# A change to a kernel

A Trainium2 kernel in Tile. Each change is traced through the code before it is run; then its result is given, and at the end why.

## The inputs

From the reference program:

~~~python
D_MODEL = 1024
BATCH = 1
SEQ = 512
DEPTH = 1
CHUNK = 64
GMLP_BLOCK = 128
GMLP_WIDTH = D_MODEL
GMLP_GROUPS = 8
GMLP_GROUP_DIM = GMLP_WIDTH // GMLP_GROUPS
MLSTM_HEADS = 4
MLSTM_HEAD_DIM = 256
MLSTM_WIDTH = MLSTM_HEADS * MLSTM_HEAD_DIM
CONV_K = 4
FFN_DIM = 4 * D_MODEL
EPS = 1e-6
OFF_U = 0
OFF_V = OFF_U + GMLP_WIDTH
OFF_Q = OFF_V + GMLP_WIDTH
OFF_K = OFF_Q + MLSTM_WIDTH
OFF_MV = OFF_K + MLSTM_WIDTH
OFF_O = OFF_MV + MLSTM_WIDTH
OFF_I = OFF_O + MLSTM_WIDTH
OFF_F = OFF_I + MLSTM_HEADS
OFF_GA = OFF_F + MLSTM_HEADS
OFF_GB = OFF_GA + D_MODEL
IN_COLS = OFF_GB + D_MODEL
_first_inputs = first_inputs
_narrow_inputs = first_inputs
DEPTH_2 = 2
HEAD_DIM = 64
A_HEADS = 4
DILATED_PATTERNS = ((128, 1), (512, 4), (2048, 16))
WIN_BLOCK = 64
B_HEADS = 8
MLA_Q_LORA = 384
MLA_KV_LORA = 256
MLA_NOPE = 64
MLA_ROPE = 32
MLA_V = 64
ROPE_THETA = 10000.0
C_HEADS = 4
DIFF_QK = 32
DIFF_V = 64
D_FF = 2816
QUERY_BLOCK = 128
NEG_INF = -1e30
def setup_inputs(seed=0):
    out = dict(first_inputs(seed))
    for name, value in second_inputs(seed + 1).items():
        if name != "x":
            out[name + "_2"] = value
    return out
def setup_inputs(seed=0):
    import zlib
    import numpy as np
    out = dict(_drawn_inputs(seed))
    spreads = {}
    factors = {'conv_b': 6.487,
     'ffn1_norm_2': 8.0,
     'mix_norm_2': 8.0,
     'mla_q_norm_2': 8.0,
     'mla_w_uq_2': 5.788,
     'mla_kv_norm_2': 8.0,
     'diff_lambda_q1_2': 8.0,
     'diff_lambda_k1_2': 8.0,
     'diff_lambda_q2_2': 8.0,
     'diff_lambda_k2_2': 8.0,
     'diff_head_norm_2': 41.789,
     'ffn2_norm_2': 8.0,
     'final_norm_2': 8.061}
    for name, (base, spread) in spreads.items():
        noise = np.random.default_rng([zlib.crc32(name.encode()), seed]).standard_normal(out[name].shape)
        drawn = base * np.exp(spread * noise) if base else spread * noise
        out[name] = __import__('jax').numpy.asarray(drawn.astype(out[name].dtype))
    for name, factor in factors.items():
        out[name] = (out[name] * factor).astype(out[name].dtype)
    return out
~~~

## The kernel

This version passes the check below. Parts that the changes do not touch are left out, as marked.

~~~python
import math
from contextlib import ExitStack
import numpy as np
import concourse.bass as bass
import concourse.tile as tile
from concourse import mybir
from concourse._compat import with_exitstack
F32 = mybir.dt.float32
F32R = mybir.dt.float32r
I32 = mybir.dt.int32
AF = mybir.ActivationFunctionType
ALU = mybir.AluOpType
AX = mybir.AxisListType
PSUM = bass.MemoryType.PSUM
P = 128
T = 512
NT = 4
D = 1024
KT = 8
EPS = 1e-6
NEG = -1e30
PRIO = 0
SLOT = 1032
CYCLE = 1 / 2400.0
# ... lines 25 to 27 left out
PAR = {}
_n = 0
for _name, _w in [
    ("norm1", 8), ("norm2", 8), ("final1", 8), ("ffn1n0", 8), ("ffn1n1", 8), ("mixn0", 8), ("mixn1", 8),
    ("ffn2n0", 8), ("ffn2n1", 8), ("final2", 8), ("bada", 48), ("convw", 64), ("convb", 16), ("hng", 8),
    ("qn0", 3), ("qn1", 3), ("kvn0", 2), ("kvn1", 2), ("dhn0", 1), ("dhn1", 1), ("gbi", 1), ("gbf", 1),
    ("lam0", 128), ("lam1", 128),
]:
    PAR[_name] = (_n, _n + _w)
    _n += _w
NPAR = _n
CST = {}
_n = 0
for _name, _w in [("ident", 128), ("selp", 512), ("mrot", 128), ("g", 896), ("bones", 2), ("inv", 1), ("ph", 1),
                  ("p2h", 1), ("p2l", 1)]:
    CST[_name] = (_n, _n + _w)
    _n += _w
NCST = _n
FM1 = []
for _h in range(4):
    FM1 += [("q", 2 * _h), ("q", 2 * _h + 1), ("k", 2 * _h), ("k", 2 * _h + 1)]
    if _h:
        FM1 += [("o", 2 * _h), ("o", 2 * _h + 1), ("gb", 2 * _h), ("gb", 2 * _h + 1)]
for _g in range(8):
    FM1 += [("u", _g), ("ga", _g)]
FM1_AT = {k: i for i, k in enumerate(FM1)}
FM2 = ["aq0", "aq1", "ak0", "ak1", "cq0", "cq1", "cq2", "ckv0", "ckv1", "kpe", "dq0", "dq1", "dk0", "dk1"]
FM2_AT = {k: i for i, k in enumerate(FM2)}
TWO_PI = 2.0 * math.pi
CW1 = 6.28125
CW2 = float(np.float32(np.frombuffer(np.uint32(
    np.frombuffer(np.float32(TWO_PI - CW1).tobytes(), np.uint32)[0] & 0xFFFFF000).tobytes(), np.float32)[0]))
CW3 = float(np.float32(TWO_PI - CW1 - CW2))
MAGIC = 12582912.0
MIX_ORDER = [6, 7, 0, 1, 2, 3, 4, 5]
HEADS = "d0 d1 a0 a1 d2 d3 a2 a3 m0 m1 m2 m3 m4 m5 m6 m7"
PIECE = {"d": 2.5, "a": 2.5, "m": 0.4}
LAG = 2
EARLY = 4
POOL2 = (True, True, False, 8)
JOBS = "vd dq0 dk0 dq1 aq0 ak0 va dk1 aq1 ak1 cq0 cq1 cq2 ckv0 ckv1 kr vb qk0 qk1 qk2 qk3"
WBUFS = (3, 3, 2)
SLOTS = 29
POOL1 = ('q',)
ORDERED = {"start": ("PE","DVE"), "rest": ("PE",), "gmlp": (), "heads": (), "mix": ("PE",), "ffn": ("PE",)}
NORM_ACT = (1, 3)
CHAIN = (4.0, 4.0, 3.0, 4.0)
LAM_INIT = [0.8 - 0.6 * math.exp(-0.3 * l) for l in range(2)]
SLOPES = [2.0 ** (-(i + 1)) for i in range(8)]
class Chain:
    def __init__(self, net, gen):
        self.net, self.gen, self.at, self.done = net, gen, net.t, False
        net.chains.append(self)
        self.run()
    def run(self):
        while not self.done and self.at <= self.net.t:
            self.step()
    def step(self):
        try:
            self.at = self.net.t + next(self.gen)
        except StopIteration:
            self.done = True
            self.net.chains.remove(self)
    def finish(self):
        while not self.done:
            self.step()
def drain(gen):
    while True:
        try:
            next(gen)
        except StopIteration as e:
            return e.value
class Net:
    def __init__(self, ctx, tc, a, dbg=None):
        self.tc, self.nc, self.a, self.dbg = tc, tc.nc, a, dbg or {}
        nc = self.nc
        pool = lambda name, bufs, **k: ctx.enter_context(tc.tile_pool(name=name, bufs=bufs, **k))
        self.cp = pool("const", 1)
        self.wp = pool("weights", 3)
        self.big = pool("big", SLOTS)
        self.tp = pool("tmp", 7)
        self.sp = pool("small", 4)
        self.ps = pool("psum", 1, space=PSUM)
        self.psb = {"g": 3, "s": 2, "t": 2, "v": 1}
        self.small = "t"
        self.t, self.chains = 0.0, []
        cst = self.cp.tile([P, NCST], F32, name="cst")
        par = self.cp.tile([P, NPAR], F32, name="par")
        self.cst, self.parp = cst, par
        self.x = self.cp.tile([P, KT, T], F32, name="x")
        nc.sync.dma_start(out=par, in_=a["par"])
        self.ones = self.cp.tile([P, 2], F32, name="ones")
        nc.gpsimd.memset(self.ones, 1.0)
        self.mhalf = self.cp.tile([P, 8], F32, name="mhalf")
        nc.gpsimd.memset(self.mhalf, -0.5)
    def par(self, name, i=0, n=1):
        s = PAR[name][0] + i
        return self.parp[:, s:s + n]
    def c(self, name):
        s, e = CST[name]
        return self.cst[:, s:e]
    def slot(self, name, dt=F32R):
        return self.big.tile([P, SLOT], dt, name=name, tag="slot")
    def tmp(self, name, dt=F32, n=T):
        t = self.tp.tile([P, T], dt, name=name, tag="tmp")
        return t if n == T else t[:, :n]
    def tiny(self, name, n=8, tag=None, bufs=None):
        return self.sp.tile([P, n], F32, name=name, tag=tag or f"tiny{n}", **({"bufs": bufs} if bufs else {}))
    def spend(self, us):
        self.t += us
        for c in list(self.chains):
            c.run()
    def in_order(self, phase):
        return self.tc.manual_schedule(engines={getattr(mybir.EngineType, e) for e in ORDERED[phase]}) if ORDERED[phase] else ExitStack()
    def bank(self, tag, name):
        tag = self.small if tag == "small" else tag
        return self.ps.tile([P, T], F32, name=name, tag=tag, bufs=self.psb[tag])
    def split(self, hi, lo, src, pool=False):
        self.nc.scalar.activation(hi, src, AF.Copy)
        (self.nc.gpsimd if pool else self.nc.vector).tensor_tensor(lo, src, hi.bitcast(F32), op=ALU.subtract)
    def split_scaled(self, hi, lo, src, col):
        self.nc.scalar.activation(hi, src, AF.Copy, scale=col)
        self.nc.vector.scalar_tensor_tensor(lo, src, col, hi.bitcast(F32), op0=ALU.mult, op1=ALU.subtract)
    def weights(self, src, nk, n, pool=False):
        nc = self.nc
        f = nk * n
        with self.tc.high_priority(offset=PRIO):
            lo = self.wp.tile([P, 1024], F32R, name="wlo", tag="wlo", bufs=WBUFS[0])
            hi = self.wp.tile([P, 1024], F32R, name="whi", tag="whi", bufs=WBUFS[1])
            raw = self.wp.tile([P, 1024], F32, name="wraw", tag="wraw", bufs=WBUFS[2])
            self.last_load = nc.sync.dma_start(out=raw[:, :f], in_=src[:, :f])
            nc.scalar.activation(hi[:, :f], raw[:, :f], AF.Copy)
            (nc.gpsimd if pool else nc.vector).tensor_tensor(lo[:, :f], raw[:, :f], hi[:, :f].bitcast(F32), op=ALU.subtract)
        return (hi[:, :f].rearrange("p (k n) -> p k n", k=nk), lo[:, :f].rearrange("p (k n) -> p k n", k=nk))
    def mm3(self, out, ah, al, bh, bl, start, stop):
        mm = self.nc.tensor.matmul
        mm(out, ah, bh, start=start, stop=False)
        mm(out, ah, bl, start=False, stop=False)
        mm(out, al, bh, start=False, stop=stop)
    def g_gemm(self, out, w, act, k0=0, start=True, stop=True, cols=slice(None)):
        wh, wl = w
        nk = wh.shape[1]
        for k in range(nk):
            xh, xl = act[k0 + k]
            self.mm3(out, wh[:, k, cols], wl[:, k, cols], xh, xl, start and k == 0, stop and k == nk - 1)
            self.spend(3 * T * CYCLE)
            yield
    def gemm_fm(self, *args, **k):
        drain(self.g_gemm(*args, **k))
    def act_slots(self, name, nk):
        out = []
        for i in range(nk):
            s = self.slot(f"{name}{i}")[:, :1024].rearrange("p (s t) -> p s t", s=2)
            out.append((s[:, 0], s[:, 1]))
        return out
    def wide(self, name, n, dt=F32R):
        out = []
        for i in range((n + 1) // 2):
            s = self.slot(f"{name}{i}", dt)[:, :1024].rearrange("p (s t) -> p s t", s=2)
            out += [s[:, 0], s[:, 1]]
        return out[:n]
    def split_mod(self, hi, lo, src, rb, scale, shift):
        nc = self.nc
        t = self.tmp("xr")
        nc.vector.scalar_tensor_tensor(t, src, scale, rb, op0=ALU.mult, op1=ALU.mult)
        nc.scalar.activation(hi, t, AF.Identity, bias=shift)
        nc.vector.scalar_tensor_tensor(lo, t, shift, hi.bitcast(F32), op0=ALU.add, op1=ALU.subtract)
    def g_rsqrt(self, ss, scale, n, tag=None, eps=EPS):
        nc = self.nc
        ms, y, t = self.tiny("ms"), self.tiny("y", tag=tag), self.tiny("t")
        ms, y, t = ms[:, :n], y[:, :n], t[:, :n]
        nc.vector.tensor_scalar(ms, ss, scale, eps, op0=ALU.mult, op1=ALU.add)
        nc.gpsimd.tensor_tensor(y, ms, self.mhalf[:, :n], op=ALU.pow)
        yield 1.6
        nc.vector.tensor_tensor(t, y, y, op=ALU.mult)
        nc.vector.tensor_tensor(t, t, ms, op=ALU.mult)
        nc.vector.tensor_scalar(t, t, -0.5, 1.5, op0=ALU.mult, op1=ALU.add)
        nc.vector.tensor_tensor(y, y, t, op=ALU.mult)
        return y
    def rsqrt(self, *args, **k):
        return drain(self.g_rsqrt(*args, **k))
    def tok_sum(self, acc, rows=P, what=None, n=1):
        ps = self.bank("small", "toksum")
        what = self.ones[:, 0:1] if what is None else what
        for j in range(NT):
            self.nc.tensor.matmul(ps[:, j * n:(j + 1) * n], acc[:rows, j * P:(j + 1) * P], what[:rows], start=True, stop=True)
        return ps[:, :NT * n]
    def g_bcast(self, f8, name, out=None):
        nc = self.nc
        pt = self.bank("small", "bc_t")
        nc.tensor.transpose(pt[:8, :P], f8, self.c("ident"))
        ft = self.sp.tile([8, P], F32, name="bc_f", tag="bc_f", bufs=2)
        nc.vector.tensor_copy(ft, pt[:8, :P])
        yield 0.6
        pb = self.bank("small", "bc_b")
        sel = self.c("selp")
        for j in range(NT):
            nc.tensor.matmul(pb[:, j * P:(j + 1) * P], sel[:8, j * P:(j + 1) * P], ft, start=True, stop=True)
        self.t += 1.4
        yield 0.2
        if out is None:
            out = self.sp.tile([P, T], F32, name=name, tag="rb", bufs=3)
        nc.scalar.activation(out, pb, AF.Copy)
        return out
    def g_bcast4(self, r, name, **k):
        f8 = self.tiny("f8")
        for h in range(2):
            self.nc.vector.tensor_copy(f8[:, 4 * h:4 * h + 4], r)
        yield 1.2
        return (yield from self.g_bcast(f8, name, **k))
    def bcast4(self, *args, **k):
        return drain(self.g_bcast4(*args, **k))
    def sq_acc(self, acc, src, first, scale=None):
        nc = self.nc
        if first:
            nc.scalar.activation(acc, src, AF.Square, **({"scale": scale} if scale is not None else {}))
            return
        t = self.tmp("sq")
        nc.scalar.activation(t, src, AF.Square, **({"scale": scale} if scale is not None else {}))
        nc.vector.tensor_tensor(acc, acc, t, op=ALU.add)
    def acc(self, name):
        return self.sp.tile([P, T], F32, name=name, tag="acc", bufs=2)
    def start(self):
        nc, a = self.nc, self.a
        x = self.x
        self.cb = self.slot("cb", F32)[:, :1024]
        nc.sync.dma_start(out=self.cb, in_=a["c"])
        nc.scalar.activation(self.cb, self.cb, AF.Silu)
        for i in range(4):
            nc.sync.dma_start(out=x[:, 2 * i:2 * i + 2], in_=a["x"][:, i * 1024:(i + 1) * 1024].rearrange("p (k t) -> p k t", k=2))
        nc.sync.dma_start(out=self.cst[:, :640], in_=a["cst"][:, :640])
        self.raw = self.cp.tile([P, 48], F32, name="modraw")
        self.mod = self.cp.tile([P, 48], F32, name="mod")
        acc = self.acc("acc0")
        for k in range(KT):
            self.sq_acc(acc, x[:, k], k == 0)
        b1 = self.tiny("b1", 8)
        nc.vector.tensor_scalar(b1, self.par("bada", 8, 8), 1.0, None, op0=ALU.add)
        xs = self.act_slots("xn", KT)
        outs = [self.bank("g", "slab0"), self.bank("g", "slab1"), self.bank("g", "slab2"), self.bank("s", "slab3"), self.bank("s", "slab4")]
        slab = lambda k: self.weights(a["w1s"][k], 5, P, pool=True)
        aw, ww, sc1 = {}, {}, {}
        def load(k):
            if k < KT:
                aw[k] = [self.ada_load(t) for t in (k, 8 + k)]
        def modulation(k):
            self.ada_row(k, aw[k][0], False)
            yield
            self.ada_row(8 + k, aw[k][1], False)
            sc1[k] = self.tiny("sc1", 1, bufs=4)
            nc.vector.tensor_scalar(self.mod[:, k:k + 1], self.raw[:, k:k + 1], self.par("bada", k), None, op0=ALU.add)
            nc.vector.tensor_scalar(sc1[k], self.raw[:, 8 + k:9 + k], b1[:, k:k + 1], self.par("norm1", k), op0=ALU.add, op1=ALU.mult)
        for k in range(2):
            load(k)
# ... lines 282 to 288 left out
        for k in range(KT):
            (xh, xl), shift, t = xs[k], self.mod[:, k:k + 1], self.tmp("xr")
            nc.vector.scalar_tensor_tensor(t, x[:, k], sc1[k], rb, op0=ALU.mult, op1=ALU.mult)
            nc.scalar.activation(xh, t, AF.Identity, bias=shift)
            ahead = iter(())
            if k + 2 < KT:
# ... lines 295 to 297 left out
                next(ahead)
            nc.vector.scalar_tensor_tensor(xl, t, shift, xh.bitcast(F32), op0=ALU.add, op1=ALU.subtract)
            drain(ahead)
            wh, wl = ww[k]
            for i, o in enumerate(outs):
                nc.tensor.matmul(o, wh[:, i], xh, start=k == 0, stop=False)
                nc.tensor.matmul(o, wl[:, i], xh, start=False, stop=False)
            for i, o in enumerate(outs):
                nc.tensor.matmul(o, wh[:, i], xl, start=False, stop=k == KT - 1)
            self.spend(15 * T * CYCLE)
        nc.sync.dma_start(out=self.cst[:, 640:], in_=a["cst"][:, 640:])
        self.xs = xs
        return outs
    def ada_load(self, t):
        s = self.slot("ada", F32)[:, :1024]
        self.nc.sync.dma_start(out=s, in_=self.a["ada"][t])
        return s
    def ada_row(self, t, s, pool):
        nc = self.nc
        o = self.raw[:, t:t + 1]
        if pool:
            nc.gpsimd.tensor_tensor(s, s, self.cb, op=ALU.mult)
            nc.scalar.activation(s, s, AF.Copy, accum_out=o)
        else:
            nc.vector.tensor_tensor_reduce(s, s, self.cb, 1.0, 0.0, op0=ALU.mult, op1=ALU.add, accum_out=o)
    def g_ada(self):
        for t in range(16, 48, 8):
            for i in range(8):
                s = self.ada_load(t + i)
                yield 4.0
                self.ada_row(t + i, s, True)
                yield 4.5
            self.nc.vector.tensor_tensor(self.mod[:, t:t + 8], self.raw[:, t:t + 8], self.par("bada", t, 8), op=ALU.add)
    def g_gates(self, ps):
        nc = self.nc
        raw = self.slot("c1raw", F32)
        nc.sync.dma_start(out=raw[:, :768], in_=self.a["cst1"])
        self.cR = self.slot("cR")
        rows = iter(self.wide("gate", 10, F32))
# ... lines 337 to 345 left out
        nc.vector.tensor_scalar(d, u, -1.0, None, op0=ALU.add)
        nc.vector.tensor_tensor(d, e, d, op=ALU.subtract)
        nc.scalar.activation(e, u, AF.Ln)
        nc.scalar.activation(u, e, AF.Exp, scale=-1.0)
# ... lines 350 to 363 left out
        A = row()
        nc.vector.tensor_tensor_scan(A, mask, cc, 0.0, op0=ALU.add, op1=ALU.max)
        m = u
        nc.vector.tensor_tensor(m, b, A, op=ALU.add)
        pc = self.bank("t", "cols")
        for j in range(NT):
            nc.tensor.transpose(pc[:, 4 * j:4 * j + 4], cc[:, j * P:(j + 1) * P], self.c("ident")[:4, :4])
            nc.tensor.transpose(pc[:, 16 + 4 * j:20 + 4 * j], m[:, j * P:(j + 1) * P], self.c("ident")[:4, :4])
# ... lines 372 to 376 left out
        self.ccol = self.cp.tile([P, 16], F32, name="ccol")
        self.emcol = self.cp.tile([P, 16], F32, name="emcol")
        nc.vector.tensor_copy(self.ccol, pc[:, :16])
        nc.scalar.activation(self.emcol, pc[:, 16:32], AF.Exp, scale=-1.0)
        for j in range(NT):
            R = self.tmp("R")[:4]
# ... lines 383 to 396 left out
    def conv(self, ps, t, hi, lo):
        nc = self.nc
        y = self.tmp("conv")
        w = lambda k: self.par("convw", 16 * k + t)
        nc.scalar.activation(y, ps, AF.Identity, bias=self.par("convb", t), scale=w(3))
        for s in (1, 2, 3):
            nc.vector.scalar_tensor_tensor(y[:, s:], ps[:, :T - s], w(3 - s), y[:, s:], op0=ALU.mult, op1=ALU.add)
        nc.scalar.activation(y, y, AF.Silu)
        self.split(hi, lo, y)
    def fm1(self, key):
        out = self.bank("g", f"{key[0]}{key[1]}")
        self.gemm_fm(out, self.weights(self.a["w1f"][FM1_AT[key]], KT, P, pool=key[0] in POOL1), self.xs)
        return out
# ... lines 410 to 422 left out
    def g_mlstm(self, h, qk, v, gates):
# ... lines 424 to 433 left out
        def decay(J):
            n = T - J * P
            pr = self.bank("v", "decay")
            sel = cR[:36, 2 * P + h * P:2 * P + (h + 1) * P]
            nc.tensor.matmul(pr[:, :P], sel, self.rr[J][:36, J * P:(J + 1) * P], start=True, stop=False)
            nc.tensor.matmul(pr[:, :P], identR, caus, start=False, stop=True)
            if n > P:
                nc.tensor.matmul(pr[:, P:n], sel, self.rr[J][:36, (J + 1) * P:], start=True, stop=True)
            w = self.tmp("w")
            nc.scalar.activation(w[:, :n], pr[:, :n], AF.Exp, bias=self.ccol[:, 4 * J + h:4 * J + h + 1])
            return w
        def scores(J):
            n = T - J * P
            sc = self.bank("s", "msc")
            for k in range(2):
                s = slice(J * P, (J + 1) * P)
                self.mm3(sc[:, :n], ks[k][0][:, s], ks[k][1][:, s], qs[k][0][:, J * P:], qs[k][1][:, J * P:], k == 0, k == 1)
            self.t += 6 * n * CYCLE
            return sc
        def weigh(J, w, sc):
            n = T - J * P
            nc.vector.scalar_tensor_tensor(w[:, :n], sc[:, :n], 1.0 / 16.0, w[:, :n], op0=ALU.mult, op1=ALU.mult)
            s, o = spots[J]
            hi, lo = s[:, o:o + n], s[:, o + n:o + 2 * n]
            self.split(hi, lo, w[:, :n])
            pj.append((hi, lo))
# ... lines 460 to 470 left out
        for I in range(NT):
# ... lines 472 to 480 left out
            bs = self.sp.tile([P, 6], F32, name="bst", tag="bst", bufs=3)
            nc.vector.bn_stats(bs, num[:, I, :256])
            nc.vector.bn_aggr(st[:, I], bs)
        d3 = num[:, :, 256:257].rearrange("p i n -> p (i n)")
# ... lines 485 to 491 left out
        rs = yield from self.g_rsqrt(var, 1.0, NT)
        nc.vector.tensor_tensor(rs, rs, den, op=ALU.mult)
        yield 1.3
        for I in range(NT):
# ... lines 496 to 500 left out
                nc.tensor.transpose(pt[:, I * P:(I + 1) * P], y[:, I, k * P:(k + 1) * P], self.c("ident"))
# ... lines 502 to 505 left out
    def ogate(self, kk, o=None, gb=None):
        nc = self.nc
        nc.scalar.activation(self.yb[kk], self.fm1(("o", kk)) if o is None else o, AF.Sigmoid)
        t = self.tmp("sgb")
        nc.scalar.activation(t, self.fm1(("gb", kk)) if gb is None else gb, AF.Sigmoid)
        nc.vector.tensor_tensor(self.yb[kk], self.yb[kk], t, op=ALU.mult)
    def mv(self, h):
        nc = self.nc
        outs = self.tm_proj(self.a["w1t"][h], "g", "mv", self.xs)
        vh = self.slot("mvh").rearrange("p (j n) -> p j n", j=NT)
        vl = self.slot("mvl")[:, :1024].rearrange("p (j n) -> p j n", j=NT)
        nc.gpsimd.memset(vh[:, :, 256:258].bitcast(F32), 1.0)
        for j in range(NT):
            self.split(vh[:, j, :256], vl[:, j], outs[j])
        return vh, vl
# ... lines 521 to 585 left out
    def g_layernorm(self, v, gain, shift):
        nc = self.nc
        st = self.tiny("gst", 8).rearrange("p (j n) -> p j n", j=NT)
        for j in range(NT):
            bs = self.sp.tile([P, 2, 6], F32, name="gbst", tag="gbst", bufs=2)
# ... lines 591 to 594 left out
        rs = yield from self.g_rsqrt(st[:, :, 1:2].rearrange("p j n -> p (j n)"), 1.0, NT)
# ... lines 596 to 603 left out
    def block1_rest(self, mg):
# ... lines 605 to 609 left out
        shift, sh = mod[:, 24:32], self.sp.tile([P, KT, 2], F32R, name="sh", tag="sh", bufs=1)
# ... lines 611 to 620 left out
        def modulated():
            while norm.rb is None:
                yield 0.5
            for k in range(KT):
                self.split_mod(xs[k][0], xs[k][1], x[:, k], norm.rb, s2[:, k:k + 1], mod[:, 24 + k:25 + k])
                yield 1.3
# ... lines 627 to 632 left out
            def evacuate(i, o, shifted):
                t = self.tmp("relu")
                if shifted is None:
                    nc.scalar.activation(t, o, AF.Relu)
                else:
                    norm.finish()
                    c = self.tiny("ffc", 1, bufs=4)
                    nc.vector.tensor_reduce(c, shifted, axis=AX.X, op=ALU.add)
                    nc.vector.tensor_tensor(t, o, norm.rb, op=ALU.mult)
                    nc.scalar.activation(t, t, AF.Relu, bias=c)
                nc.vector.tensor_tensor(t, t, t, op=ALU.mult)
                self.split(hid[i][0], hid[i][1], t)
# ... lines 645 to 695 left out
    def residual(self, n, o, scale, nx, gain, acc):
        nc, x = self.nc, self.x
        if scale is None:
            nc.vector.tensor_tensor(x[:, n], o, x[:, n], op=ALU.add)
        else:
            nc.vector.scalar_tensor_tensor(x[:, n], o, scale, x[:, n], op0=ALU.mult, op1=ALU.add)
        if nx is not None:
            self.split_scaled(nx[n][0], nx[n][1], x[:, n], self.par(gain, n))
        self.sq_acc(acc, x[:, n], n == 0)
    def norm(self, acc, keep=None):
        def gen():
            yield 3.6
            ps = self.tok_sum(acc)
            self.t += 0.6
            yield 0.4
            box.r = yield from self.g_rsqrt(ps, 1.0 / D, NT, tag=keep)
            box.rb = yield from self.g_bcast4(box.r, "rb")
        box = Chain(self, gen())
        box.r = box.rb = None
        return box
# ... lines 716 to 745 left out
    def g_tables(self):
        nc, a = self.nc, self.a
        pi = self.tmp("posi", I32)
        pj = self.sp.tile([P, 4], I32, name="posj", tag="posj", bufs=1)
# ... lines 750 to 752 left out
        self.posr = self.cp.tile([P, T], F32, name="posr")
        self.posc = self.cp.tile([P, 32], F32, name="posc")
        yield 5.0
        after = nc.vector.tensor_copy(self.posr, pi)
# ... lines 757 to 759 left out
        nc.vector.tensor_scalar(ang, self.posr, self.c("inv"), None, op0=ALU.mult)
        nc.vector.tensor_scalar(k, ang, 1.0 / TWO_PI, self.c("ph"), op0=ALU.mult, op1=ALU.add)
# ... lines 762 to 769 left out
        self.rot = self.cp.tile([P, T], F32, name="rot")
# ... lines 771 to 774 left out
    def lam(self, l):
        nc = self.nc
        pl = self.par(f"lam{l}", 0, 128).rearrange("p (a b n) -> p a b n", a=2, b=2)
        t = self.tiny("lamt", 64, tag="lamt", bufs=1).rearrange("p (a n) -> p a n", a=2)
        nc.vector.tensor_tensor(t, pl[:, :, 0], pl[:, :, 1], op=ALU.mult)
        s = self.tiny("lams", 2)
        nc.vector.tensor_reduce(s, t, axis=AX.X, op=ALU.add)
        nc.scalar.activation(s, s, AF.Exp)
        out = self.tiny("lam", 1, tag=f"lam{l}", bufs=1)
        nc.vector.tensor_tensor(out, s[:, 1:2], s[:, 0:1], op=ALU.subtract)
        nc.vector.tensor_scalar(out, out, -LAM_INIT[l], None, op0=ALU.add)
        return out
    def pt_slot(self):
        return [self.slot(n)[:, :1024].rearrange("p (b q) -> p b q", b=NT) for n in ("pth", "ptl")]
    def mix(self, l, xs, norm, gain):
# ... lines 790 to 794 left out
        def get(chain, name):
            while getattr(chain, name) is None:
                chain.step()
            return getattr(chain, name)
        def feature(key, done):
            def run(w):
                o = self.bank("g", key)
                yield from self.g_gemm(o, w, xs)
                yield from done(o)
            return lambda: self.weights(a["w2f"][l, FM2_AT[key]], KT, P, pool=True), run
        def scaled(key, factor=1.0):
            def done(o):
                t = self.tmp("qf")
                nc.vector.scalar_tensor_tensor(t, o, factor, get(norm, "rb"), op0=ALU.mult, op1=ALU.mult)
                qk = self.act_slots(key, 1)[0]
                self.split(*qk, t, POOL2[2])
                S[key] = qk
                yield
            return feature(key, done)
        def split_values(out, o, scale, n):
            out, o = out.rearrange("p (h s c) -> p h s c", h=n, s=2), o.rearrange("p (h c) -> p h c", h=n)
            self.split_scaled(out[:, :, 0], out[:, :, 1], o, scale)
# ... lines 817 to 836 left out
            def done(o):
                if i == 0:
                    S[name], S[name, "acc"] = [], self.acc("accq")
                t = self.act_slots(f"{name}{i}", 1)[0]
                S[name].append(t)
                self.split_scaled(*t, o, self.par(gn, i))
                self.sq_acc(S[name, "acc"], o, i == 0)
                if i == n - 1:
                    S[name, "norm"] = box = Chain(self, last())
                    box.s = box.b = None
                yield
# ... lines 848 to 874 left out
            def done(o):
                t = self.tmp("kpt")
                nc.vector.tensor_tensor(t, o, get(norm, "rb"), op=ALU.mult)
                nc.vector.tensor_tensor(t, t, self.rot, op=ALU.mult)
                S["kk"] = [self.act_slots(f"kk{i}", 2) for i in range(2)]
                S["rotation"] = Chain(self, rotation(t))
                yield
            def rotation(t):
                yield CHAIN[3]
                pk = self.bank("g", "krot")
                nc.tensor.matmul(pk, self.c("mrot"), t, start=True, stop=True)
                self.t += 4 * T * CYCLE
                yield 0.2
                for i in range(2):
                    for hh in range(2):
                        rope = slice(64 - 64 * hh, 128 - 64 * hh)
                        hi, lo = S["kk"][i][hh]
                        self.split(hi[rope], lo[rope], pk[rope])
                    yield 1.5
            return feature("kpe", done)
        def latent_values():
            def run(w):
                vb = [self.slot(f"vb{j}")[:, :1024] for j in range(NT)]
                ckv = S["ckv"]
                for j in range(NT):
                    o = self.bank("g", "vb")
                    for k in range(2):
                        s = slice(j * P, (j + 1) * P)
                        self.mm3(o, ckv[k][0][:, s], ckv[k][1][:, s], w[0][:, k], w[1][:, k], k == 0, k == 1)
                        self.spend(3 * T * CYCLE)
                        yield
                    split_values(vb[j], o, get(S["ckv", "norm"], "s")[:, j:j + 1], 8)
                S["vb"] = vb
# ... lines 908 to 975 left out
        def filler():
            w = jobs[0][0]()
            for i, (_, run) in enumerate(jobs):
                ahead = jobs[i + 1][0]() if i + 1 < len(jobs) else None
                yield from run(w)
                w = ahead
            yield from output()
        fill = filler()
        owed = [0.0]
        def pieces(us):
            owed[0] = min(owed[0] + us, 5.0)
            while owed[0] > 0:
                start = self.t
                if next(fill, "wait") == "wait":
                    break
                owed[0] -= self.t - start
        def need(*keys):
            for k in keys:
                while k not in S:
                    next(fill)
        def slope_dist(h, j):
            bias = self.tmp("bias")
            nc.scalar.activation(bias, self.posr, AF.Abs, bias=self.posc[:, 4 * h + j:4 * h + j + 1], scale=SLOPES[h])
            return bias
        def softmax(p, src, mn, sm, scale):
            nc.scalar.activation(p, src, AF.Exp, bias=mn, scale=scale, accum_out=sm)
        def scores(q, k):
            sc = self.bank("s", "sc")
            self.mm3(sc, *q, *k, True, True)
            self.spend(3 * T * CYCLE)
            return sc
        def rest(st, j, p, values, h):
            tr = self.bank("t", "ptr")
            for b in range(NT):
                nc.tensor.transpose(tr[:, b * P:(b + 1) * P], p[:, b * P:(b + 1) * P], self.c("ident"))
            self.spend(0.45)
            yield
            if j % 2 == 0:
                st["pt"] = self.pt_slot()
            ph, pl = st["pt"]
            s = slice((j % 2) * P, (j % 2 + 1) * P)
            pt, t4 = st["pt"], tr.rearrange("p (b q) -> p b q", b=NT)
            nc.scalar.activation(ph[:, :, s], t4, AF.Copy)
            yield
            nc.vector.tensor_tensor(pl[:, :, s], t4, ph[:, :, s].bitcast(F32), op=ALU.subtract)
            yield
            if j % 2:
                if j == 1:
                    st["out"] = self.bank("v", "pv")
                o = st["out"][:, (j // 2) * 256:(j // 2) * 256 + 256]
                for b in range(NT):
                    for i in range(2):
                        nc.tensor.matmul(o, values[b][:, h * P:(h + 1) * P], pt[i][:, b], start=b + i == 0, stop=b + i == NT)
                    self.spend(2 * 256 * CYCLE)
            yield
        def diff_tile(st, h, j):
# ... lines 1032 to 1040 left out
            for c in range(2):
                f = slice(64 * hh + 32 * c, 64 * hh + 32 * c + 32)
                sc = scores([t[f, j * P:(j + 1) * P] for t in dq], [t[f] for t in dk])
                p, mn = self.tmp("p"), self.tiny("mn", 1, bufs=4)
                nc.vector.tensor_tensor_reduce(p, sc, bias, 1.0, 3.0e38, op0=ALU.add, op1=ALU.min, accum_out=mn)
                softmax(p, p, mn, ss[c], -1.0)
                ps.append(p)
            yield
            w = self.tiny("w", 1, bufs=4)
            nc.vector.reciprocal(w, ss[1])
            nc.vector.tensor_scalar(w, w, ss[0], self.lams[l], op0=ALU.mult, op1=ALU.mult)
            nc.vector.scalar_tensor_tensor(ps[0], ps[1], w, ps[0], op0=ALU.mult, op1=ALU.add)
            yield
            yield from rest(st, j, ps[0], S["vd"], h)
            if j == NT - 1:
                if hh == 0:
                    S["od"] = self.sp.tile([P, T], F32, name="od", tag="od", bufs=1)
# ... lines 1058 to 1061 left out
        def diff_norm(pr, od, s0):
            sqd = self.tmp("sqd")
            nc.scalar.activation(sqd, od, AF.Square)
            yield CHAIN[1]
            st = self.tok_sum(sqd, what=self.c("bones"), n=2)
            self.t += 0.6
            yield 0.4
# ... lines 1069 to 1074 left out
            nc.vector.scalar_tensor_tensor(y, y, 1.0 - LAM_INIT[l], f8, op0=ALU.mult, op1=ALU.mult)
            yield CHAIN[2]
            fb = yield from self.g_bcast(y, "fb")
            yield 1.0
            t = self.tmp("odn")
            nc.vector.scalar_tensor_tensor(t, od, self.par(f"dhn{l}"), fb, op0=ALU.mult, op1=ALU.mult)
            mixed[6 + pr] = self.act_slots("mixd", 1)[0]
            self.split(*mixed[6 + pr], t)
            ready[6 + pr] = True
        def normalise(p, sm, on_act=False):
            rs = self.tiny("rs", 1, bufs=4)
            nc.vector.reciprocal(rs, sm)
            if on_act:
                nc.scalar.activation(p, p, AF.Copy, scale=rs)
            else:
                nc.vector.tensor_scalar(p, p, rs, None, op0=ALU.mult)
        def add_parts(out, o, hh):
            rows = slice(64 * hh, 64 * hh + 64)
            nc.scalar.activation(out[rows], o[64:], AF.Copy)
            nc.vector.tensor_tensor(out[rows], o[:64], out[rows], op=ALU.add)
        def keep(st, i, hh):
            if hh == 0:
                S["pair"] = self.sp.tile([P, T], F32, name="pair", tag="od", bufs=1)
            add_parts(S["pair"], st["out"], hh)
            if hh:
                mixed[i] = self.act_slots("mix", 1)[0]
                self.split(*mixed[i], S["pair"])
                ready[i] = True
        def dil_tile(st, h, j):
            pr, hh = h // 2, h % 2
            need("va", f"aq{pr}", f"ak{pr}")
            bias = slope_dist(2 * h, j)
            nc.gpsimd.tensor_tensor(bias, bias, self.c("g")[:, (3 - j) * P:(3 - j) * P + T], op=ALU.add)
            yield
            rows = slice(64 * hh, 64 * hh + 64)
            sc = scores([t[rows, j * P:(j + 1) * P] for t in S[f"aq{pr}"]], [t[rows] for t in S[f"ak{pr}"]])
            p, mn, sm = self.tmp("p"), self.tiny("mn", 1, bufs=4), self.tiny("sm", 1, bufs=4)
            nc.vector.tensor_tensor_reduce(p, sc, bias, 1.0, 3.0e38, op0=ALU.add, op1=ALU.min, accum_out=mn)
            softmax(p, p, mn, sm, -1.0)
            yield
            normalise(p, sm)
            yield
            yield from rest(st, j, p, S["va"], h)
            if j == NT - 1:
                keep(st, pr, hh)
            yield
        def latent_tile(st, h, j):
            pr, hh = h // 2, h % 2
            need("vb", ("qq", pr))
            yield
            sc = scores([t[:, j * P:(j + 1) * P] for t in S["qq", pr][hh]], S["kk"][pr % 2][hh])
            p, mn, sm = self.tmp("p"), self.tiny("mn", 1, bufs=4), self.tiny("sm", 1, bufs=4)
            nc.vector.tensor_reduce(mn, sc, axis=AX.X, op=ALU.max, negate=True)
            softmax(p, sc, mn, sm, 1.0)
            if j == NT - 1:
                scored[0] = h + 1
            yield
            normalise(p, sm, j in NORM_ACT)
            yield
            yield from rest(st, j, p, S["vb"], h)
            if j == NT - 1:
                keep(st, 2 + pr, hh)
            yield
        kinds = {"d": diff_tile, "a": dil_tile, "m": latent_tile}
        tiles = []
        for name in HEADS.split():
            st = {}
            tiles += [(name[0], kinds[name[0]](st, int(name[1]), j)) for j in range(NT)]
        n = len(tiles)
        with self.in_order("ffn"):
            need("vd", "dq0", "dk0")
        for t in range(-1, n + 3 + LAG + 1):
            for lag in (3 + LAG, 1 + LAG, -1, 0, 2 + LAG, 1 + LAG, 1, LAG):
                if 0 <= t - lag < n:
                    next(tiles[t - lag][1])
            pieces(PIECE[tiles[min(max(t, 0), n - 1)][0]])
        for _ in fill:
            pass
        self.small = "t"
        return nx, self.norm(acc)
    def run(self):
        nc, a = self.nc, self.a
# ... lines 1157 to 1159 left out
        for l in range(2):
            xs, norm = self.ffn(xs, norm, 2 * l, f"mixn{l}")
            with self.in_order("mix"):
                xs, norm = self.mix(l, xs, norm, f"ffn2n{l}")
            xs, norm = self.ffn(xs, norm, 2 * l + 1, "ffn1n1" if l == 0 else None)
        norm.finish()
        for n in range(KT):
            t = self.tmp("out")
            nc.vector.scalar_tensor_tensor(t, self.x[:, n], self.par("final2", n), norm.rb, op0=ALU.mult, op1=ALU.mult)
            nc.sync.dma_start(out=a["out"][n], in_=t)
@with_exitstack
def body(ctx: ExitStack, tc: tile.TileContext, aps):
    Net(ctx, tc, aps).run()
def _units(w):
    K, N = w.shape
    return w.reshape(K // P, P, N // P, P).transpose(2, 1, 0, 3).reshape(N // P, P, K)
def _fm(v):
    return np.asarray(v).reshape(-1, P).T
def _tm(w, n):
    w = w[:, n * 256:(n + 1) * 256].reshape(2, 4, P, 256)
    return w.transpose(0, 2, 1, 3).reshape(2, P, 1024)
def consts():
    cst = np.zeros((P, NCST), np.float32)
    def put(name, v):
        v = np.asarray(v, np.float32)
        s = CST[name][0]
        cst[:v.shape[0], s:s + v.shape[1]] = v
    put("ident", np.eye(P))
    i = np.arange(P)
    put("mrot", (i[:, None] % 32 == i[None, :] % 32) & (i[:, None] < 64))
    d = np.abs(np.arange(896)[None, :] - 384 - i[:, None])
    mult = (d <= 64).astype(int) + ((d % 4 == 0) & (d <= 256)) + (d % 16 == 0)
    put("g", np.where(mult > 0, -np.log(np.maximum(mult, 1)), -NEG))
    sel = np.zeros((8, NT, P), np.float32)
    for j in range(NT):
        sel[j, j, :64] = 1
        sel[4 + j, j, 64:] = 1
    put("selp", sel.reshape(8, 512))
    put("bones", np.stack([i < 64, i >= 64], 1))
    inv = np.float32(10000.0) ** (-np.arange(16, dtype=np.float32) / np.float32(16))
    quad = np.concatenate([inv, inv, -inv, inv])
    put("inv", np.tile(quad, 2)[:, None])
    cosr = np.tile(np.concatenate([np.ones(32), np.zeros(32)]), 2)[:, None]
    put("ph", 0.25 * cosr)
    hi = np.float32(math.pi / 2)
    put("p2h", hi * cosr)
    put("p2l", np.float32(math.pi / 2 - float(hi)) * cosr)
    c1 = np.zeros((P, 768), np.float32)
    c1[:, :P] = np.eye(P)
    c1[:, P:2 * P] = np.where(i[:, None] > i[None, :], NEG, 0.0)
    for h in range(4):
        c1[h, (2 + h) * P:(3 + h) * P] = 1
        c1[32 + h, (2 + h) * P:(3 + h) * P] = 1
    return cst, c1
def layout(I):
    g = lambda n: np.asarray(I[n])
    A = {}
    A["x"] = g("x")[0].T.reshape(KT, P, T).transpose(1, 0, 2).reshape(P, KT * T)
    par = np.zeros((P, NPAR), np.float32)
    def put(name, v):
        s = PAR[name][0]
        par[:v.shape[0], s:s + v.shape[1]] = v
    put("norm1", _fm(g("norm1_g")[0]))
    put("norm2", _fm(g("norm2_g")[0]))
    put("final1", _fm(g("final_g")))
    for l in range(2):
        put(f"ffn1n{l}", _fm(g("ffn1_norm_2")[l]))
        put(f"mixn{l}", _fm(g("mix_norm_2")[l]))
        put(f"ffn2n{l}", _fm(g("ffn2_norm_2")[l]))
        put(f"qn{l}", _fm(g("mla_q_norm_2")[l]))
        put(f"kvn{l}", _fm(g("mla_kv_norm_2")[l]))
        put(f"dhn{l}", np.tile(g("diff_head_norm_2")[l], 2)[:, None])
        lam = np.concatenate([g(f"diff_lambda_{n}_2")[l] for n in ("q1", "k1", "q2", "k2")])
        put(f"lam{l}", np.broadcast_to(lam, (P, P)))
    put("final2", _fm(g("final_norm_2")))
    put("bada", _fm(g("b_ada")[0]))
    cw = g("conv_w")[0]
    put("convw", np.concatenate([_fm(cw[k]) for k in range(4)], axis=1))
    put("convb", _fm(g("conv_b")[0]))
    put("hng", _fm(g("mlstm_hn_g")[0]))
    gb = g("mlstm_gate_b")[0]
    put("gbi", gb[0][:, None])
    put("gbf", gb[1][:, None])
    A["par"] = par
    A["cst"], A["cst1"] = consts()
    A["c"] = np.broadcast_to(g("c")[0], (P, D))
    A["ada"] = g("w_ada")[0].T.reshape(48, P, D)
    w = g("w_in")[0]
    off = {n: i * D for i, n in enumerate(("u", "v", "q", "k", "mv", "o"))}
    off["ga"] = 6 * D + 8
    off["gb"] = 7 * D + 8
    gate = np.zeros((D, P), np.float32)
    gate[:, 0:4] = w[:, 6 * D:6 * D + 4]
    gate[:, 32:36] = w[:, 6 * D + 4:6 * D + 8]
    slab = np.concatenate([w[:, off["o"]:off["o"] + 256], w[:, off["gb"]:off["gb"] + 256], gate], axis=1)
    A["w1s"] = slab.reshape(KT, P, 640)
    A["w1f"] = _units(np.concatenate([w[:, off[n] + P * i:off[n] + P * i + P] for n, i in FM1], axis=1))
    A["w1t"] = np.stack([_tm(w[:, off["mv"]:off["mv"] + D], h) for h in range(4)]
                        + [_tm(w[:, off["v"]:off["v"] + D], n) for n in range(4)])
    A["lnt"] = np.broadcast_to(np.concatenate([g("gmlp_ln_g")[0], g("gmlp_ln_b")[0]]), (P, 2 * D))
    wsT = g("gmlp_ws")[0].transpose(2, 0, 1).reshape(P, 1024)
    A["wsb"] = np.concatenate([wsT, np.broadcast_to(g("gmlp_bs")[0].reshape(1024), (P, 1024))], axis=1)
    A["w1o"] = _units(g("w_out")[0])
    A["w1a"] = _units(g("w_ff1")[0])
    A["w1b"] = _units(g("w_ff2")[0]).reshape(8, P, 2, 2, 1024).transpose(2, 0, 3, 1, 4)
    pos = g("positions_2")[0]
    A["posr"] = np.broadcast_to(pos, (P, T))
    A["posc"] = pos.reshape(NT, P).T
    gate, up, down = [], [], []
    for l in range(2):
        for f in ("ffn1", "ffn2"):
            gate.append(np.stack([_units(g(f"{f}_w_gate_2")[l]), _units(g(f"{f}_w_up_2")[l])], axis=1))
            d = np.zeros((8, P, 3, 1024), np.float32)
            d.reshape(8, P, 3072)[:, :, :FF2] = _units(g(f"{f}_w_down_2")[l])
            down.append(d.transpose(0, 2, 1, 3))
    A["w2g"] = np.stack(gate)
    A["w2d"] = np.stack(down)
    fm, tm, q, kv = [], [], [], []
    for l in range(2):
# ... lines 1279 to 1281 left out
        C = 768 + 672
        fm.append(_units(np.concatenate([w[:, 0:512], w[:, 768:768 + 640], pe, sw, pe, sw, w[:, C:C + 512]], axis=1)))
        tm.append(np.stack([_tm(w[:, 512:768], 0), _tm(w[:, C + 512:C + 768], 0)]))
        uq = g("mla_w_uq_2")[l].reshape(384, 8, 96)
        n, t = uq[:, :, :64], uq[:, :, 64:]
        s = np.concatenate([t[:, :, 16:], t[:, :, :16]], axis=2)
# ... lines 1288 to 1302 left out
def kernel(**inputs):
    import concourse.bacc as _bacc
    from concourse.bass_utils import run_bass_kernel_spmd as _run
    arrays = layout(inputs)
    nc = _bacc.Bacc("TRN2", target_bir_lowering=False, num_devices=1)
    aps = {n: nc.dram_tensor(f"in_{n}", v.shape, mybir.dt.from_np(v.dtype), kind="ExternalInput").ap() for n, v in arrays.items()}
    aps["out"] = nc.dram_tensor("out", (KT, P, T), F32, kind="ExternalOutput").ap()
    with tile.TileContext(nc, schedule_with_timeline_sim=True) as tc:
        body(tc, aps)
    r = _run(nc, [{f"in_{n}": v for n, v in arrays.items()}], core_ids=[0])
    out = np.asarray(r.results[0]["out"])
    return np.ascontiguousarray(out.reshape(D, T).T)[None]
~~~

## The check

Each version is built for the chip and then run in the instruction-level simulator with its race detector on. The run must end, and the outputs must be finite and agree with the reference within bounds. A version can fail by a data race, a semaphore race, a deadlock, NaN or inf, wrong values, a read of memory that it has not written, or a refusal by the build. The simulator fills memory that was never written with NaN and refuses most reads of bytes that still belong to an earlier tile. Tile gives a tile its slot at its first write; tiles of one tag take their slots in the order in which the code first writes them, while other ready work may be reordered; a deadlock over slots is found when the kernel is built.

## Change 1, to the kernel above

~~~diff
--- before.py
+++ after.py
@@ -59,18 +59,18 @@
     np.frombuffer(np.float32(TWO_PI - CW1).tobytes(), np.uint32)[0] & 0xFFFFF000).tobytes(), np.float32)[0]))
 CW3 = float(np.float32(TWO_PI - CW1 - CW2))
 MAGIC = 12582912.0
-MIX_ORDER = [6, 7, 0, 1, 2, 3, 4, 5]
-HEADS = "d0 d1 a0 a1 d2 d3 a2 a3 m0 m1 m2 m3 m4 m5 m6 m7"
+MIX_ORDER = [6, 0, 2, 7, 3, 1, 4, 5]
+HEADS = "d0 d1 a0 a1 m0 m1 d2 d3 m2 m3 a2 a3 m4 m5 m6 m7"
 PIECE = {"d": 2.5, "a": 2.5, "m": 0.4}
 LAG = 2
 EARLY = 4
 POOL2 = (True, True, False, 8)
-JOBS = "vd dq0 dk0 dq1 aq0 ak0 va dk1 aq1 ak1 cq0 cq1 cq2 ckv0 ckv1 kr vb qk0 qk1 qk2 qk3"
+JOBS = "vd dq0 dk0 aq0 ak0 va cq0 cq1 cq2 ckv0 ckv1 kr vb qk0 dq1 dk1 qk1 aq1 ak1 qk2 qk3"
 WBUFS = (3, 3, 2)
 SLOTS = 29
 POOL1 = ('q',)
 ORDERED = {"start": ("PE","DVE"), "rest": ("PE",), "gmlp": (), "heads": (), "mix": ("PE",), "ffn": ("PE",)}
-NORM_ACT = (1, 3)
+NORM = {"a": "vvvv", "m": "vava"}
 CHAIN = (4.0, 4.0, 3.0, 4.0)
 LAM_INIT = [0.8 - 0.6 * math.exp(-0.3 * l) for l in range(2)]
 SLOPES = [2.0 ** (-(i + 1)) for i in range(8)]
@@ -1081,13 +1081,13 @@
             mixed[6 + pr] = self.act_slots("mixd", 1)[0]
             self.split(*mixed[6 + pr], t)
             ready[6 + pr] = True
-        def normalise(p, sm, on_act=False):
+        def normalise(p, sm, engine="v"):
             rs = self.tiny("rs", 1, bufs=4)
             nc.vector.reciprocal(rs, sm)
-            if on_act:
+            if engine == "a":
                 nc.scalar.activation(p, p, AF.Copy, scale=rs)
             else:
-                nc.vector.tensor_scalar(p, p, rs, None, op0=ALU.mult)
+                (nc.vector if engine == "v" else nc.gpsimd).tensor_scalar(p, p, rs, None, op0=ALU.mult)
         def add_parts(out, o, hh):
             rows = slice(64 * hh, 64 * hh + 64)
             nc.scalar.activation(out[rows], o[64:], AF.Copy)
@@ -1112,7 +1112,7 @@
             nc.vector.tensor_tensor_reduce(p, sc, bias, 1.0, 3.0e38, op0=ALU.add, op1=ALU.min, accum_out=mn)
             softmax(p, p, mn, sm, -1.0)
             yield
-            normalise(p, sm)
+            normalise(p, sm, NORM["a"][j])
             yield
             yield from rest(st, j, p, S["va"], h)
             if j == NT - 1:
@@ -1129,7 +1129,7 @@
             if j == NT - 1:
                 scored[0] = h + 1
             yield
-            normalise(p, sm, j in NORM_ACT)
+            normalise(p, sm, NORM["m"][j])
             yield
             yield from rest(st, j, p, S["vb"], h)
             if j == NT - 1:
@@ -1144,7 +1144,7 @@
         with self.in_order("ffn"):
             need("vd", "dq0", "dk0")
         for t in range(-1, n + 3 + LAG + 1):
-            for lag in (3 + LAG, 1 + LAG, -1, 0, 2 + LAG, 1 + LAG, 1, LAG):
+            for lag in (1 + LAG, -1, 0, 2 + LAG, 1 + LAG, 1, LAG, 3 + LAG):
                 if 0 <= t - lag < n:
                     next(tiles[t - lag][1])
             pieces(PIECE[tiles[min(max(t, 0), n - 1)][0]])
~~~

### Trace

1. The diff, hunk by hunk.
 - `MIX_ORDER` becomes `[6, 0, 2, 7, 3, 1, 4, 5]`: the order in which `mixed` entries are used.
 - `HEADS` puts m0 m1 before d2 d3, and m2 m3 before a2 a3. Tile indices: d0 0-3, d1 4-7, a0 8-11, a1 12-15, m0 16-19, m1 20-23, d2 24-27, d3 28-31, m2 32-35.
 - `JOBS` moves cq, ckv, kr, vb and qk0 ahead of dq1, dk1, aq1 and ak1: tag `slot` of pool `big`, 29 slots.
 - `NORM` replaces `NORM_ACT`, and `normalise` takes an engine letter: `p`, `rs`.
 - The lag tuple, with LAG = 2, goes from (5, 3, -1, 0, 4, 3, 1, 2) to (3, -1, 0, 4, 3, 1, 2, 5): banks `v` and `t`, tag `od`.

2. `NORM`. "vvvv" for a-heads sends every tile to `nc.vector.tensor_scalar`. "vava" sends j = 1 and j = 3 to `nc.scalar.activation(p, p, AF.Copy, scale=rs)`, the set that `(1, 3)` named. The gpsimd arm is never taken. Operands are unchanged, and both calls to `normalise` are updated. Closed.

3. Lag order. A latent tile has eight `next` steps: `need` at -1, scores at 0, normalise at 1, transposes at 2, the `ph` copy and `pl` subtraction at the two visits of 3, the pv matmul at 4, `keep` at 5. Each tile still takes its steps in that order, since 3 appears twice and 4 lies between those visits at another tile. Does moving lag 5 to the end upset the single `v` bank? Head a0 ends at tile 11, so `keep` is at t = 16. Head a1's `st["out"] = self.bank("v", "pv")` comes at tile 13, lag 4, t = 17. The read is still traced before the next bank is taken. Closed by those two t values.

4. Tag `od`, one buffer. `S["od"]` is read at the end of `diff_norm`, after `CHAIN[1]` and `CHAIN[2]`. For d3, lag 5 falls at t = 36, and m2 allocates `pair` at t = 40; m3's first pv is at t = 41. Could the chain's broadcast matmuls be traced after m3's pv, which needs the `v` bank that `pair` must drain? The printed yields put the last broadcast near 10 us, and the five iterations between advance about 10 us, depending on how much `pieces` runs. Part of `diff_norm` is left out. This stays possible, not settled.

5. `JOBS` and the 29 slots: which slots are live together? `feature` runs `self.g_gemm(o, w, xs)`, so `xs` must survive until its last feature job. In the old list that was kr, before vb. In the new list dq1, dk1, aq1 and ak1 come after qk0, so all of `xs` survives through vb and qk0. `xs` has 8 entries of hi and lo, 1024 columns a pair, hence 8 slots (`act_slots` gives one slot per entry; `ffn`, which builds these, is partly left out).

6. Trip t = 15, where lag -1 reaches tile 16 (m0) and calls `need("vb", ("qq", pr))`. Everything through qk0 must be traced by then. Slots still having later readers:
 - `xs`: 8, for dq1 dk1 aq1 ak1.
 - `S["kk"] = [self.act_slots(f"kk{i}", 2) for i in range(2)]`: 4.
 - `vb = [self.slot(f"vb{j}")...]` for NT: 4.
 - cq0 cq1 cq2: 3, and ckv0 ckv1: 2, one `act_slots(..., 1)` each. qk1 to qk3 still follow; `latent_qk` is partly left out, but a later pair's query and key need these latents.
 - qq for pair 0: 2, one per `hh`.
 - vd and va: four heads of 128 columns for four token blocks, 2048 columns each, so at least 2 slots each, 4 together. vd is needed by d2 d3, va by a2 a3.
 Sum: 8 + 4 + 4 + 3 + 2 + 2 + 4 = 27.

7. Additions to the 27. aq0 and ak0 are live until tile 15's scores at lag 0, after this `need`: 2. The `pt` pair of tiles 12 and 13 was taken at lag 3 in this same trip: 2. The pair of tiles 10 and 11 is read by pv at lag 4, after the `need`: 2. That makes 33 against 29.
 Is the excess only transient? Tile 15's scores and tile 11's pv could free 4, which returns the count to 29 if PE gets that far past the vb and qk0 banks. So this moment alone does not prove a cycle, and the next trips must be followed.

8. Comparison with the old list at vb. `xs` is gone (-8), while aq1 ak1 are present (+2). The long-lived sum is then at most 21, with room for two `pt` pairs and a few `mixed` entries in 29. The count therefore agrees with `SLOTS = 29` for the passing version.

9. Middle trips, t = 17 to 23, new version. aq0 and ak0 are gone, leaving 27 long-lived. `mixed[6] = self.act_slots("mixd", 1)[0]` adds 1, then `mixed[0]`, written when a1's `keep` runs at t = 20, adds 1: 29. Neither is freed soon, because `filler` reaches `yield from output()` only after every job has run. No slot is left for `pt_slot()`, which takes two for every two tiles, nor for dq1 and dk1, which d2 needs at t = 23. Even with only `mixed[6]` the total is 28, and a `pt` pair makes 30.

10. Can anything free a slot without those writes? `xs` is released only after ak1, behind dq1, dk1, qk1 and aq1 in `JOBS`. Those matmuls are on PE, and `ORDERED["mix"]` holds PE to traced order by `with self.in_order("mix")`. Ahead of them stand pv matmuls that read `pt[i][:, b]`, whose first write waits for slots; tiles of one tag are also first written in code order, so a later allocation cannot overtake. vd waits for d2 d3, va for a2 a3, cq and ckv for qk3, vb and kk for the remaining m heads, all later on PE. Could running jobs early avoid it? That would free `xs` only after adding dq1, dk1, qk1's qq and aq1, while the m heads need their own `pt` pairs. The cycle closes: the `pt` write waits for a slot, the slot waits for a later PE matmul, and that matmul waits behind a pv that reads `pt`.

11. `MIX_ORDER`. It still names 0 to 7 once each, so every `mixed` entry has a reader; the summation order of the output changes only rounding. `mixing` and `output` are partly left out. No fault is shown here.

12. Weighing. The slot cycle follows from the job order on any schedule that keeps PE in order, with 27 long-lived slots plus `mixed` and `pt` against 29, and is met when the kernel is built. The `od` timing of step 4 is only possible and would have the same form. The uncertainty lies in the unseen `latent_qk`, `values` and `ffn` allocations. The expected outcome is a deadlock over slots found at build time.

Verdict before the run: it deadlocks (chance of passing: 10 in 100).

### Result

The version deadlocked.

~~~text
DeadlockException: Deadlock detected!
Tile vb3_10229 (needed by I-10282, InstActivation from kernel.py::149) is waiting for a slot of tag 'slot' of pool 'big' (bufs=29); all of that tag's slots are held by ak00_9457, aq00_9355, ckv00_10109, ckv10_10159, cq00_9807, cq10_9896, cq20_10007, cs0_10155, kk00_10216, kk01_10217, mixd0_10094, pth_10086, pth_9956, ptl_9957, va0_9668, va1_9669, vb0_10226, vb1_10227, vb2_10228, vd0_9194, vd1_9195, xs0_8310, xs1_8311, xs2_8312, xs3_8313, xs4_8314, xs5_8315, xs6_8316, xs7_8317.
Tile whi_10583 (needed by I-10586, InstActivation from kernel.py::159) is waiting for a slot of tag 'whi' (without tag= or offset=, a tile's tag is its name) of pool 'weights' (bufs=3); all of that tag's slots are held by whi_10221, whi_10285, whi_10371.
Tile bc_b_10298 (needed by I-10299, InstMatmult from kernel.py::225) is waiting for a slot of tag 'g' of pool 'psum' (bufs=3); all of that tag's slots are held by kb_10294, krot_10269, vb_10265.
Tile wraw_10771 (needed by I-10772, InstDMACopy from kernel.py::158) is waiting for a slot of tag 'wraw' (without tag= or offset=, a tile's tag is its name) of pool 'weights' (bufs=2); all of that tag's slots are held by wraw_10584, wraw_10648.
If the tiles on a line above must be live at the same time, raise bufs= for their tag or give some of them another tag.
  line 1310, in kernel: with tile.TileContext(nc, schedule_with_timeline_sim=True) as tc:
~~~

## Trying a fix

Steps 5 to 7 counted the shortage at t = 15; by the message, `vb3` waits while `xs0` to `xs7`, both `vd` and both `va` share 29 slots with latents and `pt`. `JOBS` with `HEADS` set it off; a repair must retire `xs` and one value pair before `vb`.

~~~diff
--- before.py
+++ after.py
@@ -61,10 +61,10 @@
 MAGIC = 12582912.0
 MIX_ORDER = [6, 0, 2, 7, 3, 1, 4, 5]
-HEADS = "d0 d1 a0 a1 m0 m1 d2 d3 m2 m3 a2 a3 m4 m5 m6 m7"
+HEADS = "d0 d1 d2 d3 a0 a1 m0 m1 a2 a3 m2 m3 m4 m5 m6 m7"
 PIECE = {"d": 2.5, "a": 2.5, "m": 0.4}
 LAG = 2
 EARLY = 4
 POOL2 = (True, True, False, 8)
-JOBS = "vd dq0 dk0 aq0 ak0 va cq0 cq1 cq2 ckv0 ckv1 kr vb qk0 dq1 dk1 qk1 aq1 ak1 qk2 qk3"
+JOBS = "vd dq0 dk0 dq1 dk1 aq0 ak0 va aq1 ak1 cq0 cq1 cq2 ckv0 ckv1 kr vb qk0 qk1 qk2 qk3"
 WBUFS = (3, 3, 2)
 SLOTS = 29
~~~

`kr` is now the last reader of `xs`, and the d heads end at tile 15, so `vd` is gone before m0's `need` at t = 23. The count there is likely 28: 14 latent slots, `qq` 2, `va` 2, `aq`/`ak` 4, `mixd` 2, `pt` 4. No diff head precedes a latent one directly, which relieves `od`. Prefetched `qq` pairs beside a2 and a3 leave only one spare slot, and left-out lines may take it. Chance of passing: 66 in 100.

The patched version passed the check.

The pass bears out that the two reordered lists remove the deadlock, so the patch cures the fault; it was not run on a chip. Neither line was tested alone, so "must retire `xs` and one value pair" is unproven for both parts. Steps 5 to 7 counted the shortage at t = 15, but step 7 did not take it for the deadlock. The forecast's "`pt` 4" is 3 at that `need`; its counts partly guess at left-out lines. Given up are m0 and m1 ahead of d2 and d3, m2 and m3 ahead of a2 and a3, and the early latent jobs in `JOBS`; m0 and m1 still precede a2 and a3.

## Why change 1 failed

A slot returns only after its tile's last accessor. If every holder's last accessor must follow work that waits, directly or through a bank, for a slot of the same tag, a full tag cannot drain. Here the matmul into `bc_b` waits for a bank of tag `g`; one of the three is `vb_10265`, which the write of `vb3` must drain, and `ORDERED["mix"]` keeps the later PE work that would free slots behind that matmul. Before the change, every `feature` reader of `xs` came before `vb` in `JOBS`, and `HEADS` put the m heads after all d and a heads.

On a chip. The build stops while the instructions are being ordered, so no program exists and nothing reaches a chip.

The trace in hindsight. Right pool and cause; wrong moment and waiting tile. Steps 5 and 6 decided it.

Step 7, "this moment alone does not prove a cycle", is false: the build stopped there, on `vb3`. Its pair of tiles 12 and 13, "2", is 1: `ptl` is written at the second lag-3 visit, after the `need`. It omitted `mixd0` and `cs0`. Step 6's 27 is the demand once qk0 is done; at the stop `kk` held 2 slots, not 4, `vb` 3, not 4, and `qq` none.

Step 9, "Middle trips, t = 17 to 23" where `mixed[6]` "adds 1", is false: `mixd0` already holds a slot at t = 15.

Step 10, "the `pt` write waits for a slot", is false: `vb3` waits. The PE matmul that the message names as waiting is the one for `bc_b`, which lacks a bank of tag `g`; it is not a pv that reads `pt`.

Step 8's count for the old list is tested by neither run. Step 4 stays open: the message says nothing of tag `od`, and in the patched version a0 follows d3, so its pass does not test that order.

To carry over. When a change reorders jobs or heads that share a slot pool, list the live slots at each `need`, counting first writes so far, and check which holders' last readers are traced later on an engine kept in order. If holders that only such later work can free fill `bufs` while another first write is due, and that later work stands behind something that waits for this write, directly or through a bank, that is the deadlock. A full tag whose later work can still run only waits.
